# A change to a kernel

A Trainium2 kernel in raw Bass. Each change is traced through the code before it is run; then its result is given, and at the end why.

## The inputs

From the reference program:

~~~python
D_MODEL = 2048
BATCH = 1
SEQ = 256
DEPTH = 1
CHUNK = 64
MLSTM_HEADS = 8
MLSTM_WIDTH = D_MODEL
MLSTM_HEAD_DIM = MLSTM_WIDTH // MLSTM_HEADS
QK_CONV_WIDTH = 4
POOL_GROUPS = 4
POOL_WIDTH = D_MODEL // 2
POOL_GROUP_DIM = POOL_WIDTH // POOL_GROUPS
POOL_WINDOWS = (2, 4, 8, 16)
RMS_EPS = 1e-6
IN_SPLITS = (MLSTM_WIDTH, MLSTM_WIDTH, MLSTM_WIDTH, MLSTM_WIDTH, MLSTM_WIDTH,
             MLSTM_HEADS, MLSTM_HEADS, POOL_WIDTH, POOL_WIDTH, D_MODEL, D_MODEL)
IN_WIDTH = 5 * MLSTM_WIDTH + 2 * MLSTM_HEADS + 2 * POOL_WIDTH + 2 * D_MODEL
N_META = 16
D_MIX = D_MODEL
Q_BLOCK = 128
ROPE_THETA = 10000.0
A_HEADS = 8
A_QK_DIM = 64
A_V_DIM = 2 * A_QK_DIM
A_WIDTH = A_HEADS * A_V_DIM
B_HEADS = 8
B_Q_LORA = 512
B_KV_LORA = 256
B_NOPE = 128
B_ROPE = 64
B_V_DIM = 128
B_WIDTH = B_HEADS * B_V_DIM
A_Q_COLS = A_HEADS * 2 * A_QK_DIM
A_K_COLS = A_HEADS * 2 * A_QK_DIM
A_V_COLS = A_WIDTH
A_G_COLS = A_WIDTH
B_CQ_COLS = B_Q_LORA
B_CKV_COLS = B_KV_LORA
def setup_inputs(seed=0):
    out = dict(first_inputs(seed))
    for name, value in second_inputs(seed + 1).items():
        if name != "x":
            out[name + "_2"] = value
    return out
def setup_inputs(seed=0):
    import zlib
    import numpy as np
    out = dict(_drawn_inputs(seed))
    spreads = {}
    factors = {'mlstm_i_bias': 64.0,
     'qk_conv_b': 8.0,
     'mlstm_norm_w': 2.725,
     'attn_norm_w_2': 6.274,
     'diff_lambda_2': 2.871,
     'diff_subln_w_2': 32.357,
     'mla_q_norm_w_2': 8.0,
     'mla_kv_norm_w_2': 8.0,
     'final_norm_w_2': 8.195}
    for name, (base, spread) in spreads.items():
        noise = np.random.default_rng([zlib.crc32(name.encode()), seed]).standard_normal(out[name].shape)
        drawn = base * np.exp(spread * noise) if base else spread * noise
        out[name] = jnp.asarray(drawn.astype(out[name].dtype))
    for name, factor in factors.items():
        out[name] = (out[name] * factor).astype(out[name].dtype)
    return out
~~~

## The kernel

This version passes the check below. Parts that the changes do not touch are left out, as marked.

~~~python
import math
import numpy as np
import concourse.bass as bass
from concourse import mybir
F32 = mybir.dt.float32
F32R = mybir.dt.float32r
ACT = mybir.ActivationFunctionType
ALU = mybir.AluOpType
AX = mybir.AxisListType
P = 128
D = 2048
S = 256
META = 16
L2 = S + META
KC = D // P
TOK = S // P
H = 8
HD = D // H
VW = HD + 1
EPS = 1e-6
LAM0 = 0.8 - 0.6 * math.exp(-0.3 * 0)
MLA_SCALE = (128 + 64) ** -0.5
COLS = 512
SLOT_KC = 2
SLOT = SLOT_KC * COLS
RING = 4
LEAD = 3
GROUP = KC // SLOT_KC
STAGES = (
    ("QK", ("qk", "qk"), 4),
    ("V", ("v", "v"), 2),
    ("OZ", ("o", "z"), 4),
# ... lines 33 to 39 stand in the diff
    ("UQ", ("uq", "uq", "ur"), 1),
    ("UKV", ("uk", "uk", "uv", "uv"), 1),
# ... lines 42 to 47 left out
def first_slots():
    at, out = 0, {}
    for name, kinds, times in STAGES:
        out[name] = at
# ... lines 52 to 57 stand in the diff
    return n // RING if isinstance(n, int) else (n - r) // RING
def align(n):
    return n + -n % 32
def packed(parts):
    at, out = 0, {}
    for name, n in parts:
        out[name] = (at, at + n)
        at += n
# ... lines 66 to 77 stand in the diff
    R_X, R_C, R_Y, R_Z, R_V, R_T = 49152, 83968, 116736, 149504, 165888, 182336
    KB4 = 4096
    def sb(name, shape, dt, offset):
        return nc.alloc_sbuf_tensor_at(name, shape, dt, offset=BASE + offset)
# ... lines 82 to 84 left out
    xh = sb("xh", [P, KC, S], F32R, R_X)
    xl = sb("xl", [P, KC, S], F32R, R_X + 16384)
# ... lines 87 to 89 left out
    xn = sb("xn", [P, TOK, D], F32, R_Y)
    xsq = sb("xsq", [P, TOK, D], F32, R_C)
# ... lines 92 to 97 left out
    dmat = sb("dmat", [P, 384], F32, R_Z + 3584)
    pt = sb("pt", [P, 384], F32, R_Z + 5120)
# ... lines 100 to 109 stand in the diff
    wa = sb("wa", [P, 4, META + S], F32, R_C + 4352)
    wb = sb("wb", [P, 4, META + S], F32, R_C + 8704)
# ... lines 112 to 116 left out
    T3 = T2 + align(4 * SMALL_W)
# ... lines 118 to 123 stand in the diff
    x2l = sb("x2l", [P, KC, L2], F32R, R_X + 17408)
# ... lines 125 to 127 left out
    metat = sb("metat", [P, KC, META], F32, R_V + 8192)
    aq = sb("aq", [P, H, S], F32, R_C)
    ak = sb("ak", [P, H, L2], F32, R_C + 8192)
# ... lines 131 to 138 left out
    ckvn = sb("ckvn", [P, 3, 384], F32, R_Z)
# ... lines 140 to 142 left out
    cqh = sb("cqh", [P, 4, S], F32R, R_V)
    cql = sb("cql", [P, 4, S], F32R, R_V + 4096)
# ... lines 145 to 154 left out
    pm = [sb(f"pm{b}", [P, KEYS], F32, W3 + 1664 * b) for b in range(2)]
# ... lines 156 to 161 left out
    ps = nc.alloc_psum_tensor("ps", [P, 8, 512], F32)
    def sm(name, a=0, n=None):
        lo, hi = SMALL[name]
        return small[:, lo + a:lo + a + (n or hi - lo - a)]
    def cn(name, a=0, n=None, p=P):
        lo, hi = CONST[name]
        return const[0:p, lo + a:lo + a + (n or hi - lo - a)]
    ident = cn("ident")
    def spread(ap, n):
        return ap.unsqueeze(2).to_broadcast([ap.shape[0], ap.shape[1], n])
    on = sb("on", [P, TOK, D], F32, R_Z)
    postw = sb("postw", [P, D], F32, R_X)
    xr = sb("xr", [P, TOK, D], F32, R_Y)
    sems = {}
    def sem(name):
        if name not in sems:
            sems[name] = ctx.enter_context(nc.semaphore(name))
        return sems[name]
# ... lines 180 to 183 left out
    psum_free = [sem("psum_free0"), sem("psum_free1")]
    def wait(eng, s, v):
        if not isinstance(v, int) or v > 0:
            eng.wait_ge(s, v)
    def group_numbers():
        at, outp = 0, {}
        for name, kinds, times in STAGES:
# ... lines 191 to 193 left out
    FIRST_G = group_numbers()
    def pe_group(pe, n, frees, out_at, moving, tiles, tokens, ring=0, kcs=KC, cols=COLS, before=None,
                 chunk=lambda kc: kc):
        hi, lo = moving
        for k in range(kcs // SLOT_KC):
# ... lines 199 to 208 stand in the diff
                kc = chunk(kc)
# ... lines 210 to 215 stand in the diff
                else:
                    two = tokens.stop - tokens.start <= S
# ... lines 218 to 223 stand in the diff
                                  skip_group_check=True)
                        last = pe.matmul(out_at(j), wl[r][:, c, f], hi[:, kc, tokens], start=False, stop=z,
                                         skip_group_check=True)
            last.then_inc(slots_done, 1)
    def half_bank(parity):
        return lambda j: ps[:, 2 * parity + j // 2, (j % 2) * S:(j % 2) * S + S]
    def whole_bank(first, width=COLS):
        return lambda m: ps[:, first + m, 0:width]
    def banks(parity):
        return ps[:, 2 * parity:2 * parity + 2, :].rearrange("p b (j s) -> p (b j) s", j=2)
# ... lines 234 to 241 stand in the diff
                                      sem("v_done"))
# ... lines 243 to 251 left out
    s_wosq, s_on, s_post, s_xr = sem("out_squares"), sem("out_scaled"), sem("post_w_in"), sem("x_again")
    s_t1, s_t2, s_x1, s_t3 = sem("tail_mean"), sem("tail_rstd"), sem("x1_done"), sem("tail")
    s_out = sem("stored")
    s_meta, s_mss, s_mms, s_mrs, s_mn, s_mt, s_mtc = (sem("meta_in"), sem("meta_squares"), sem("meta_mean"),
                                                      sem("meta_rstd"), sem("meta_normed"), sem("meta_turned"),
                                                      sem("meta_kept"))
    s_xkept, s_ss2, s_ms2, s_rs2, s_xs, s_xt2, s_xf2, s_xh2, s_xl2 = (
        sem("x1_kept"), sem("x1_squares"), sem("x1_mean"), sem("x1_rstd"), sem("x1_normed"), sem("x2_turned"),
        sem("x2_scaled"), sem("x2_high"), sem("x2_low"))
    s_ckc, s_cks, s_ckm, s_ckr, s_ckn, s_ckt, s_krs, s_krm, s_ckl, s_kpe = (
        sem("ckv_copied"), sem("ckv_squares"), sem("ckv_mean"), sem("ckv_rstd"), sem("ckv_normed"),
        sem("ckv_turned"), sem("kr_kept"), sem("kr_rotated"), sem("ckv_low"), sem("kpe_done"))
# ... lines 264 to 271 stand in the diff
        "queries", "scores_d", "scores_m", "max_d", "exp_d", "mix", "max_m", "exp_m", "turned_d", "kept_d",
        "sums_d", "squares", "mean", "rstd", "scale", "normed_d", "back_d", "out_d", "turned_m", "kept_m",
        "sums_m", "inverse_m", "normed_m", "back_m", "out_m")}
    s_og, s_oh, s_ol, s_fin, s_x1r, s_yn, s_ysq, s_t4, s_t5, s_t6 = (
        sem("out_gated"), sem("out_high"), sem("out_low"), sem("final_w_in"), sem("x1_back"), sem("y_summed"),
        sem("y_squares"), sem("y_mean"), sem("y_rstd"), sem("y_scaled"))
# ... lines 278 to 280 left out
    def _(sp):
        for m in range(TOK):
# ... lines 283 to 289 stand in the diff
        with sp.Fori(1, SLOTS // RING) as i:
            for r in range(RING):
                sp.wait_ge(split_done, i * RING + (r - RING + 1))
# ... lines 293 to 302 left out
        sp.wait_ge(s_xkept, 16)
        sp.wait_ge(s_out, 4 * 16)
    @block.tensor
# ... lines 306 to 321 stand in the diff
            off = 0
# ... lines 323 to 329 stand in the diff
                off += slots_of(kind)
        X, Y, Z = (xh, xl), (yh, yl), (zh, zl)
        def x_there(j, kind, k):
            pe.wait_ge(s_xl, (k * SLOT_KC + SLOT_KC - 1) // 4 + 1)
# ... lines 334 to 353 stand in the diff
            for m in range(TOK):
                last = turn(ps[:, 6, 16 * w + 8 * m:16 * w + 8 * m + 8], rows[:, row, m * P:(m + 1) * P], H)
# ... lines 356 to 416 left out
        uses = [FIRST_G["CKQ"] // 2, FIRST_G["CKQ"] // 2]
        X2 = (x2h, x2l)
        xtok = [slice(META, META + P), slice(META + P, L2)]
        pe.wait_ge(psum_free[0], uses[0])
# ... lines 421 to 445 stand in the diff
# ... lines 446 to 471 left out
        for stage in ("AK", "AV"):
            for j in range(2):
                pe_group(pe, FIRST[stage] + j * GROUP, both(), whole_bank(0, L2), X2, None, slice(0, L2),
# ... lines 475 to 486 stand in the diff
        n = FIRST["UKV"]
# ... lines 488 to 534 left out
        def quarter(p, k, odd):
# ... lines 536 to 557 left out
            if k == 3 and here:
# ... lines 559 to 562 left out
# ... lines 563 to 571 stand in the diff
        gate_group(3)
        for j in range(4):
            def out_there(k):
                if j == 0:
# ... lines 576 to 582 stand in the diff
        prev = None
        for name, kinds, times in STAGES:
# ... lines 585 to 617 left out
    def _(act):
        def drain():
            act.drain()
        def split(n, r):
            act.wait_ge(raw_in[r], 16 * slot_turn(n, r) + 16)
            wait(act, slots_done, n - RING + 1)
            act.activation(wh[r][:, :, :], raw[r][:, :, :], ACT.Copy).then_inc(wh_done, 1)
        act.sem_inc(s_htc, 1)
# ... lines 626 to 634 stand in the diff
        act.activation(wgh[:, :, :], wg[:, :, :], ACT.Copy).then_inc(s_wgh, 1)
        def evac(kind, k, i, j, done):
# ... lines 637 to 689 left out
            if kind == "wo" and k == 0:
# ... lines 691 to 693 left out
                for m in range(TOK):
                    last = act.activation(ps[:, 4 + m, :], ps[:, 2 * j + m, :], ACT.Square,
                                          accum_out=stat[:, 12 + 4 * m + q:13 + 4 * m + q])
                    drain()
# ... lines 698 to 714 stand in the diff
                act.drain().then_inc(s_cqs, 1)
# ... lines 716 to 724 stand in the diff
                act.wait_ge(slots_done, done)
                to = aq if kind == "aq" else qn
                act.activation(to[:, 4 * j:4 * j + 4, :], banks(j), ACT.Copy).then_inc(psum_free[j], 1)
            if kind == "ur" and k == 0:
                act.wait_ge(slots_done, done)
                act.activation(work[1][:, :, :], banks(0), ACT.Copy)
                act.drain().then_inc(psum_free[0], 1)
                act.sem_inc(s_qpr, 1)
            if kind == "uv" and k == 0:
# ... lines 734 to 743 stand in the diff
                act.activation(work[0][:, :, :], gates[:, bass.ds(i * 4, 4), :], ACT.Sigmoid).then_inc(s_gs, 1)
            if kind == "w2" and k == 1:
                q = i * 2 + j
                act.wait_ge(s_yn, q + 1)
# ... lines 748 to 801 left out
        def attend(kind, k, i, j):
# ... lines 803 to 814 left out
            for turn, b in enumerate(OUT_ORDER):
                if isinstance(i, int) and (kind, k, i, j) == HIGH_AT[turn]:
                    act.wait_ge(s_og, turn + 1)
# ... lines 818 to 825 stand in the diff
                act.activation(rows[:, 1, :], rows[:, 1, :], ACT.Ln, bias=1.0).then_inc(s_gact, 1)
            if kind == "v" and i == 1 and j == 0 and k == 5:
                act.wait_ge(s_gB, 1)
                act.activation(rows[:, 2, :], rows[:, 2, :], ACT.Exp, scale=-1.0).then_inc(s_gthr, 1)
            if kind in ("o", "z"):
# ... lines 831 to 840 left out
                if k == 7:
                    act.wait_ge(s_ht, h + 1)
                    wait(act, s_y, i)
# ... lines 844 to 852 stand in the diff
                act.activation(x2h[:, 4 * b:4 * b + 4, META:L2], x2f[b % 2][:, :, :], ACT.Copy).then_inc(s_xh2, 1)
        run(act, split, evac, attend, {"CKQ": between})
    @block.vector
    def _(dve):
        tt, ts, stt = dve.tensor_tensor, dve.tensor_scalar, dve.scalar_tensor_tensor
        def drain():
            dve.drain()
        def split(n, r):
            dve.wait_ge(wh_done, n + 1)
            tt(wl[r][:, :, :], raw[r][:, :, :], wh[r][:, :, :].bitcast(F32), ALU.subtract).then_inc(split_done, 1)
        dve.wait_ge(s_ss, 1)
# ... lines 864 to 874 stand in the diff
            tt(xl[:, 4 * b:4 * b + 4, :], xf[b % 2][:, :, :], xh[:, 4 * b:4 * b + 4, :].bitcast(F32),
               ALU.subtract).then_inc(s_xl, 1)
        for b in range(4):
            dve.wait_ge(s_xt, b + 1)
            if b >= 2:
                dve.wait_ge(s_xl, b - 1)
            w = sm("norm_pre", 4 * b, 4)
            tt(xf[b % 2][:, :, :], ps[:, 2 * b:2 * b + 2, :].rearrange("p b (j s) -> p (b j) s", j=2), spread(w, S),
# ... lines 883 to 888 stand in the diff
        def split_high_low(hi, lo, src, s):
            dve.tensor_copy(hi, src)
            drain()
            tt(lo, src, hi.bitcast(F32), ALU.subtract).then_inc(s, 1)
        def evac(kind, k, i, j, done):
# ... lines 894 to 986 left out
# ... lines 987 to 992 stand in the diff
                   postw[:, c].unsqueeze(1).to_broadcast([P, TOK, COLS]), ALU.mult).then_inc(psum_free[j], 1)
            if kind == "ckv":
# ... lines 995 to 1025 left out
        def quarter(p, k, odd):
# ... lines 1027 to 1030 left out
            if k == 0:
# ... lines 1032 to 1035 left out
                if here:
# ... lines 1037 to 1041 left out
                    for t, (lo, w) in enumerate(segs):
# ... lines 1043 to 1056 stand in the diff
                    dve.reciprocal(stat[:, b + 12:b + 16], stat[:, b + 8:b + 12])
# ... lines 1058 to 1066 left out
                if first >= 1:
                    dve.wait_ge(pair["back_m"], p)
                    dve.tensor_copy(oall[:, bass.ds(p + H - 1, 1), :].rearrange("p o s -> p (o s)"),
                                    ps[:, 6, 0:S]).then_inc(pair["out_m"], 1)
# ... lines 1071 to 1076 stand in the diff
            if k == 3 and here:
                dve.wait_ge(pair["squares"], p + 1)
                ts(stat[:, b + 20:b + 22], stat[:, b + 18:b + 20], 1.0 / P, EPS, ALU.mult, ALU.add).then_inc(
                    pair["mean"], 1)
        def attend(kind, k, i, j):
# ... lines 1082 to 1134 left out
            if kind == "aq" and k == 5:
# ... lines 1136 to 1138 left out
                c = slice(j * COLS, (j + 1) * COLS)
# ... lines 1140 to 1146 stand in the diff
                   cn("sin", META, S).unsqueeze(1).to_broadcast(wide), ALU.mult)
                tt(qp[:, :, :], work[1][:, :, :], cn("cos", META, S).unsqueeze(1).to_broadcast(wide), ALU.mult)
                drain()
                tt(qp[:, :, :], qp[:, :, :], work[2][:, :, :], ALU.add).then_inc(s_qp, 1)
# ... lines 1151 to 1154 left out
            for turn, b in enumerate(OUT_ORDER):
                c = slice(4 * b, 4 * b + 4)
                if isinstance(i, int) and (kind, k, i, j) == HIGH_AT[turn]:
# ... lines 1158 to 1160 left out
                    dve.wait_ge(s_oh, turn + 1)
# ... lines 1162 to 1171 stand in the diff
                drain()
# ... lines 1173 to 1185 left out
            if kind in ("o", "z"):
# ... lines 1187 to 1211 left out
                if k == 6:
# ... lines 1213 to 1215 left out
                    for m in range(TOK):
# ... lines 1217 to 1240 stand in the diff
                   x2h[:, 4 * b:4 * b + 4, META:L2].bitcast(F32), ALU.subtract).then_inc(s_xl2, 1)
            for b in range(4):
                dve.wait_ge(s_xt2, b + 1)
# ... lines 1244 to 1260 left out
                op0=ALU.mult, op1=ALU.mult).then_inc(s_t6, 1)
# ... lines 1262 to 1269 stand in the diff
        def set_down(h):
            e = const[0:H, h:h + 1] if isinstance(h, int) else const[0:H, bass.ds(h, 1)]
            pool.tensor_tensor(mrow[:, :], rows[:, 0, :], e.to_broadcast([H, S]), ALU.mult).then_inc(s_kst, 1)
            pool.tensor_copy(kst[:, :, :], qk[:, bass.ds(h * 2 + KC, 2), :]).then_inc(s_kst, 1)
# ... lines 1274 to 1287 left out
        pool.wait_ge(slots_done, FIRST["WO"])
        pool.dma_start(postw[:, :], post_w).then_inc(s_post, 16)
# ... lines 1290 to 1308 stand in the diff
            pool.drain()
# ... lines 1310 to 1317 left out
        def pair_rstd(p, odd):
            b = 64 + 40 * odd
# ... lines 1320 to 1326 stand in the diff
        set_queries(0)
# ... lines 1328 to 1348 left out
def small_array(v):
    a = np.zeros((P, SMALL_W), np.float32)
    def put(name, m):
        lo, hi = SMALL[name]
        a[:m.shape[0], lo:hi] = m
# ... lines 1354 to 1360 left out
    put("kvnorm", v["mla_kv_norm_w_2"].reshape(2, P).T)
# ... lines 1362 to 1368 stand in the diff
    def put(name, m):
        lo, hi = CONST[name]
        a[:m.shape[0], lo:hi] = m
# ... lines 1372 to 1385 left out
    put("slope", np.tile(slopes, (P, 1)))
    half = 32
    ang = (np.arange(L2, dtype=np.float32)[None, :]
           * (np.float32(10000.0) ** (-np.arange(half, dtype=np.float32) / half))[:, None]).astype(np.float32)
    put("cos", np.tile(np.cos(ang), (4, 1)))
    put("sin", np.tile(np.sin(ang), (4, 1)))
    r = np.zeros((P, P))
    for b in (0, 64):
        for f in range(half):
# ... lines 1395 to 1401 stand in the diff
        k, n = w.shape
        return w.reshape(k // (SLOT_KC * P), SLOT_KC, P, n // COLS, COLS).transpose(3, 0, 2, 1, 4)
    w_in, w2 = v["w_in"].reshape(D, -1), v["w_in_2"].reshape(D, -1)
# ... lines 1405 to 1408 left out
    wo = groups(v["w_out"].reshape(D, D))
    aq, ak, av, ag = (groups(w2[:, i * 1024:(i + 1) * 1024]) for i in range(4))
    cq, bg = groups(w2[:, 4096:4608]), groups(w2[:, 4928:5952])
    kr = w2[:, 4864:4928]
    ckv = groups(np.concatenate([w2[:, 4608:4864], kr, kr, np.zeros((D, 128), w2.dtype)], 1))
    uq = v["w_uq_2"].reshape(512, H, 192)
    uqn, uqr = groups(uq[:, :, :P].reshape(512, 1024)), groups(uq[:, :, P:].reshape(512, 512))
    ukv = v["w_ukv_2"].reshape(256, H, 2, P)
    uk, uv = groups(ukv[:, :, 0].reshape(256, 1024)), groups(ukv[:, :, 1].reshape(256, 1024))
    w2o = groups(v["w_out_2"].reshape(4, D // 4, D)[list(OUT_ORDER)].reshape(D, D))
    order = [*q, *k, *vv]
    for i in range(4):
        order += [o[i], z[i]]
    for i in range(2):
# ... lines 1423 to 1429 stand in the diff
# ... lines 1430 to 1432 left out
    w_in = v["w_in"].reshape(D, -1)
    arrays = {
# ... lines 1435 to 1441 stand in the diff
        "post_w": np.tile(v["norm_post_w"].reshape(1, D), (P, 1)),
        "final_w": np.tile(v["final_norm_w_2"].reshape(1, D), (P, 1)),
# ... lines 1444 to 1452 left out
~~~

## The check

Each version is built for the chip and then run in the instruction-level simulator with its race detector on. The run must end, and the outputs must be finite and agree with the reference within bounds. A version can fail by a data race, a semaphore race, a deadlock, NaN or inf, wrong values, a read of memory that it has not written, or a refusal by the build. The simulator fills memory that was never written with NaN and refuses most reads of bytes that still belong to an earlier tile.

## Change 1, to the kernel above

~~~diff
--- before.py
+++ after.py
@@ -33,7 +33,7 @@
     ("UZ", ("u", "zb"), 2),
     ("MG", ("ga", "pa", "gb", "pb"), 4),
     ("WO", ("wo", "wo"), 2),
-    ("CKQ", ("ckv", "cq"), 1),
+    ("CKQ", ("cq", "ckv"), 1),
     ("AK", ("ak", "ak"), 1),
     ("AV", ("av", "av"), 1),
     ("AQ", ("aq", "aq"), 1),
@@ -52,6 +52,7 @@
         at += times * sum(map(slots_of, kinds))
     return out, at
 FIRST, SLOTS = first_slots()
+GATE_W = 32 + H
 OUT_ORDER = (0, 2, 1, 3)
 HIGH_AT = (("g", 4, 3, 0), ("g", 5, 3, 0), ("w2", 2, 0, 0), ("w2", 3, 0, 0))
 def slot_turn(n, r):
@@ -66,12 +67,12 @@
     return out, at
 SMALL, SMALL_W = packed((
     ("norm_pre", 16), ("conv_w", 128), ("conv_b", 32), ("mnorm", 16), ("pscale", 8), ("attn_norm", 16),
-    ("qnorm", 4), ("kvnorm", 2), ("subln", 1), ("ibias", 1), ("fbias", 1), ("lambda", 256)))
+    ("qnorm", 4), ("kvnorm", 2), ("subln", 1), ("ibias", 1), ("fbias", 1), ("lambda", 256), ("half", 4)))
 K0 = 144
 KEYS = K0 + L2
 CONST, CONST_W = packed((
     ("ident", 128), ("ones", 128), ("dmask", 384), ("inv", 64), ("rel", KEYS), ("cmask", KEYS),
-    ("slope", 8), ("cos", L2), ("sin", L2), ("rot", 128), ("half", 4)))
+    ("slope", 8), ("cos", L2), ("sin", L2), ("rot", 128)))
 def build_program(nc, ctx, x, meta, w_stream, w_gates, pool_w, small_in, const_in, post_w, final_w, out):
     x1_dram = nc.dram_tensor("x1_kept", (P, TOK, D), F32, kind="Internal").ap()
     BASE = 16512
@@ -100,10 +101,9 @@
     hn = sb("hn", [P, TOK, HD], F32, R_Z + 6656)
     mrow = sb("mrow", [H, S], F32, R_Z + 8704)
     rows = sb("rows", [H, 6, S], F32, R_Z + 9728)
-    wg = sb("wg", [P, KC, 2 * H], F32, R_Z)
-    wgh = sb("wgh", [P, KC, 2 * H], F32R, R_Z + 1024)
-    wgl = sb("wgl", [P, KC, 2 * H], F32R, R_Z + 2048)
-    gsb = sb("gsb", [P, TOK, 2 * H], F32, R_Z + 3072)
+    wg = sb("wg", [P, KC, GATE_W], F32, R_Z)
+    wgh = sb("wgh", [P, KC, GATE_W], F32R, R_Z + 4 * KC * GATE_W)
+    wgl = sb("wgl", [P, KC, GATE_W], F32R, R_Z + 8 * KC * GATE_W)
     mh = sb("mh", [P, KC, S], F32R, R_C)
     ml = sb("ml", [P, KC, S], F32R, R_C + 16384)
     upad = sb("upad", [P, 4, META + S], F32, R_C)
@@ -118,6 +118,7 @@
     const = sb("const", [P, CONST_W], F32, T3)
     T4 = T3 + align(4 * CONST_W)
     cqn = sb("cqn", [P, TOK, COLS], F32, R_T)
+    diag = sb("diag", [P, TOK, P], F32, R_T + 2 * 4352)
     sqs = sb("sqs", [P, COLS], F32, R_T + 4352)
     stat = sb("stat", [P, 144], F32, T4)
     x2h = sb("x2h", [P, KC, L2], F32R, R_X)
@@ -199,10 +200,12 @@
             if before:
                 before(k)
             wait(pe, split_done, n + k + 1)
-            if k == 0:
-                for s, v in frees:
-                    wait(pe, s, v)
             r = (ring + k) % RING
+            def free(c, at):
+                if k == 0 and c == 0:
+                    for s, v, o in frees:
+                        if o == at:
+                            wait(pe, s, v)
             for c in range(SLOT_KC):
                 kc = k * SLOT_KC + c
                 a, z = kc == 0, kc == kcs - 1
@@ -210,6 +213,7 @@
                 if tiles:
                     for m, t in enumerate(tiles):
                         o = out_at(m)
+                        free(c, m)
                         pe.matmul(o, hi[:, kc, t], wh[r][:, c, 0:cols], start=a, stop=False)
                         pe.matmul(o, hi[:, kc, t], wl[r][:, c, 0:cols], start=False, stop=False)
                         last = pe.matmul(o, lo[:, kc, t], wh[r][:, c, 0:cols], start=False, stop=z)
@@ -218,6 +222,7 @@
                     for j in range(4):
                         f = slice(j * P, (j + 1) * P)
                         st = a and (j % 2 == 0 or not two)
+                        free(c, j)
                         pe.matmul(out_at(j), wh[r][:, c, f], hi[:, kc, tokens], start=st, stop=False,
                                   skip_group_check=True)
                         pe.matmul(out_at(j), wh[r][:, c, f], lo[:, kc, tokens], start=False, stop=False,
@@ -234,8 +239,7 @@
     s_x, s_small, s_const, s_wg = [sem("x_in0"), sem("x_in1")], sem("small_in"), sem("const_in"), sem("wg_in")
     s_ss, s_ms, s_rstd, s_xn = sem("x_squares"), sem("x_mean"), sem("x_rstd"), sem("x_normed")
     s_xt, s_xf, s_xh, s_xl = sem("x_turned"), sem("x_scaled"), sem("x_high"), sem("x_low")
-    s_wgh, s_wgl, s_gmm, s_gsb, s_grow = (sem("gate_w_high"), sem("gate_w_low"), sem("gate_sums"),
-                                          sem("gate_copied"), sem("gate_rows"))
+    s_wgh, s_wgl, s_gmm, s_grow = sem("gate_w_high"), sem("gate_w_low"), sem("gate_sums"), sem("gate_rows")
     s_gact, s_gB, s_gthr, s_gT, s_gcol = (sem("gate_log"), sem("gate_scanned"), sem("gate_bound"),
                                           sem("gate_turned"), sem("gate_columns"))
     s_acc, s_conv, s_sg, s_qk, s_v = (sem("conv_first"), sem("conv_done"), sem("conv_sigmoid"), sem("qk_done"),
@@ -264,8 +268,7 @@
     s_cqs, s_cqm, s_cqr, s_cqn, s_cqt, s_cql = (sem("cq_squares"), sem("cq_mean"), sem("cq_rstd"),
                                                 sem("cq_normed"), sem("cq_turned"), sem("cq_low"))
     s_avt, s_avm, s_avn = sem("av_kept"), sem("av_turned"), sem("av_done")
-    s_qpr, s_qpm, s_qp, s_k2, s_l1, s_l2, s_lam = (sem("qp_raw"), sem("qp_rotated"), sem("qp_done"),
-                                                   sem("second_kept"), sem("lambda_sums"), sem("lambda_exp"),
+    s_qpr, s_qpm, s_qp, s_l1, s_l2, s_lam = (sem("qp_raw"), sem("qp_rotated"), sem("qp_done"), sem("lambda_sums"), sem("lambda_exp"),
                                                    sem("lambda_done"))
     s_gsum, s_gs, s_gate = sem("gate_summed"), sem("gate_sigmoid"), sem("gate_done")
     pair = {name: sem("pair_" + name) for name in (
@@ -283,7 +286,7 @@
             sp.dma_start(xn[:, m, :], x[m * P:(m + 1) * P, :]).then_inc(s_x[m], 16)
             if m == 0:
                 sp.dma_start(small[:, :], small_in).then_inc(s_small, 16)
-                sp.dma_start(const[:, :], const_in).then_inc(s_const, 16)
+        sp.dma_start(const[:, :], const_in).then_inc(s_const, 16)
         for n in range(RING):
             sp.dma_start(raw[n][:, :, :], w_stream[n]).then_inc(raw_in[n], 16)
         sp.dma_start(wg[:, :, :], w_gates).then_inc(s_wg, 16)
@@ -306,16 +309,15 @@
     def _(pe):
         def turn(o, i, n=P):
             return pe.transpose(o, i, ident[0:n, 0:n])
-        wait(pe, s_const, 16)
-        for b in range(4):
-            for j in range(4):
-                for m in range(TOK):
-                    if b == 0 and j == 0:
-                        pe.wait_ge(s_xn, m + 1)
-                    f = (4 * b + j) * P
-                    last = turn(ps[:, 2 * b + j // 2, (j % 2) * S + m * P:(j % 2) * S + (m + 1) * P],
-                                xn[:, m, f:f + P])
-            last.then_inc(s_xt, 1)
+        def by_feature(rows_, made, s):
+            for m in range(TOK):
+                pe.wait_ge(made, m + 1)
+                for c in range(KC):
+                    last = pe.matmul(ps[:, c // 2, (c % 2) * S + m * P:(c % 2) * S + (m + 1) * P],
+                                     rows_[:, m, c * P:(c + 1) * P], diag[:, m, :], start=True, stop=True)
+                    if m == TOK - 1 and c % 4 == 3:
+                        last.then_inc(s, 1)
+        by_feature(xn, s_xn, s_xt)
         def groups(name, i, moving, token_kinds=(), before=None):
             kinds = dict((a, b) for a, b, _ in STAGES)[name]
             per = sum(map(slots_of, kinds))
@@ -323,7 +325,7 @@
             for j, kind in enumerate(kinds):
                 by_token = kind in token_kinds
                 pe_group(pe, FIRST[name] + i * per + off,
-                         [(psum_free[j % 2], FIRST_G[name] // 2 + i * (len(kinds) // 2) + j // 2)],
+                         [(psum_free[j % 2], FIRST_G[name] // 2 + i * (len(kinds) // 2) + j // 2, 0)],
                          whole_bank(2 * (j % 2)) if by_token else half_bank(j % 2), moving[kind],
                          [slice(m * P, (m + 1) * P) for m in range(TOK)] if by_token else None, slice(0, S),
                          kcs=slots_of(kind) * SLOT_KC, before=before and (lambda k, j=j, kind=kind: before(j, kind, k)))
@@ -334,20 +336,13 @@
         with pe.Fori(0, 4) as i:
             groups("QK", i, {"qk": X}, before=x_there)
         pe.wait_ge(s_wgl, 1)
-        for m in range(TOK):
-            t = slice(m * P, (m + 1) * P)
-            for kc in range(KC):
-                o = ps[:, 4, m * 16:m * 16 + 16]
-                pe.matmul(o, xh[:, kc, t], wgh[:, kc, :], start=kc == 0, stop=False)
-                pe.matmul(o, xh[:, kc, t], wgl[:, kc, :], start=False, stop=False)
-                last = pe.matmul(o, xl[:, kc, t], wgh[:, kc, :], start=False, stop=kc == KC - 1)
+        for kc in range(KC):
+            o = ps[0:GATE_W, 4, 0:S]
+            pe.matmul(o, wgh[:, kc, :], xh[:, kc, :], start=kc == 0, stop=False)
+            pe.matmul(o, wgl[:, kc, :], xh[:, kc, :], start=False, stop=False)
+            last = pe.matmul(o, wgh[:, kc, :], xl[:, kc, :], start=False, stop=kc == KC - 1)
         last.then_inc(s_gmm, 1)
         groups("V", 0, {"v": X}, token_kinds=("v",))
-        pe.wait_ge(s_gsb, 1)
-        for w in range(2):
-            for m in range(TOK):
-                last = turn(ps[0:H, 5, w * S + m * P:w * S + (m + 1) * P], gsb[:, m, w * H:(w + 1) * H])
-        last.then_inc(s_grow, 1)
         groups("V", 1, {"v": X}, token_kinds=("v",))
         pe.wait_ge(s_gthr, 1)
         for w, row in enumerate((4, 2)):
@@ -421,25 +416,19 @@
         pe.wait_ge(psum_free[1], uses[1])
         pe.wait_ge(s_mtc, 1)
         pe.wait_ge(s_wosq, 4)
-        for m in range(TOK):
-            pe.wait_ge(s_xs, m + 1)
-            for c in range(KC):
-                last = turn(ps[:, c // 2, (c % 2) * S + m * P:(c % 2) * S + (m + 1) * P], on[:, m, c * P:(c + 1) * P])
-                if m == TOK - 1 and c % 4 == 3:
-                    last.then_inc(s_xt2, 1)
+        by_feature(xr, s_xs, s_xt2)
         def x2_there(k):
             pe.wait_ge(s_xl2, (k * SLOT_KC + SLOT_KC - 1) // 4 + 1)
         def both():
-            return [(psum_free[0], uses[0]), (psum_free[1], uses[1])]
+            return [(psum_free[0], uses[0], 0), (psum_free[1], uses[1], 2)]
         def used(*parities):
             for parity in parities:
                 uses[parity] += 1
         n = FIRST["CKQ"]
-        pe.wait_ge(s_xl2, 4)
-        pe_group(pe, n, [(psum_free[0], uses[0])], lambda m: ps[:, (0, 1, 4)[m], 0:384], X2,
+        pe_group(pe, n, [(psum_free[0], uses[0], 0)], whole_bank(0), X2, xtok, None, before=x2_there)
+        used(0)
+        pe_group(pe, n + GROUP, [(psum_free[1], uses[1], 0)], whole_bank(2, 384), X2,
                  [slice(0, P), slice(P, 2 * P), slice(L2 - P, L2)], None, cols=384)
-        used(0)
-        pe_group(pe, n + GROUP, [(psum_free[1], uses[1])], whole_bank(2), X2, xtok, None)
         used(1)
         def second(stage, j, k):
             if stage == "AK" and j == 1 and k == 2:
@@ -475,12 +464,12 @@
                          before=lambda k: second(stage, j, k))
                 used(0, 1)
         for j in range(2):
-            pe_group(pe, FIRST["AQ"] + j * GROUP, [(psum_free[j], uses[j])], half_bank(j), X2, None,
+            pe_group(pe, FIRST["AQ"] + j * GROUP, [(psum_free[j], uses[j], 0)], half_bank(j), X2, None,
                      slice(META, L2), before=lambda k: second("AQ", j, k))
             used(j)
         n = FIRST["UQ"]
         for j in range(3):
-            pe_group(pe, n, [(psum_free[j % 2], uses[j % 2])], half_bank(j % 2), (cqh, cql), None, slice(0, S),
+            pe_group(pe, n, [(psum_free[j % 2], uses[j % 2], 0)], half_bank(j % 2), (cqh, cql), None, slice(0, S),
                      kcs=4, ring=n % RING)
             used(j % 2)
             n += 2
@@ -563,9 +552,11 @@
                 pe.wait_ge(pair["exp_m"], p + 1)
                 turned(pm[odd], pair["turned_m"])
         def gate_group(q):
-            pe_group(pe, FIRST["G"] + q * GROUP, [(s_gsum, q)] if not isinstance(q, int) or q else both(),
+            pe_group(pe, FIRST["G"] + q * GROUP, [(s_gsum, q, 0)] if not isinstance(q, int) or q else [],
                      half_bank(0), X2, None, slice(META, L2), ring=FIRST["G"] % RING,
                      before=lambda k: quarter(q * 2 + k // 4, k % 4, k // 4))
+        pe.wait_ge(psum_free[0], uses[0])
+        pe.wait_ge(psum_free[1], uses[1])
         gate_group(0)
         with pe.Fori(1, 3) as q:
             gate_group(q)
@@ -576,7 +567,7 @@
                     if k < 2:
                         quarter(H, k, 0)
                     pe.wait_ge(s_ol, k // 2 + 1)
-            pe_group(pe, FIRST["W2"] + j * GROUP, [(s_yn, j - 1)] if j >= 2 else [(s_gsum, 4)],
+            pe_group(pe, FIRST["W2"] + j * GROUP, [(s_yn, j - 1, 0)] if j >= 2 else [(s_gsum, 4, 0)],
                      whole_bank(2 * (j % 2)), (oh, ol), [slice(0, P), slice(P, S)], None,
                      ring=FIRST["W2"] % RING, before=out_there, chunk=lambda kc: OUT_ORDER[kc // 4] * 4 + kc % 4)
     def run(eng, split, evac, attend, breaks):
@@ -626,9 +617,9 @@
         for m in range(TOK):
             act.wait_ge(s_x[m], 16)
             act.activation(xsq[:, m, :], xn[:, m, :], ACT.Square, accum_out=stat[:, m:m + 1]).then_inc(s_ss, 1)
-        for n in range(LEAD):
-            split(n, n)
         for b in range(4):
+            if b < LEAD:
+                split(b, b)
             act.wait_ge(s_xf, b + 1)
             act.activation(xh[:, 4 * b:4 * b + 4, :], xf[b % 2][:, :, :], ACT.Copy).then_inc(s_xh, 1)
         act.wait_ge(s_wg, 16)
@@ -698,17 +689,16 @@
                 act.drain().then_inc(s_wosq, 1)
             if kind == "ckv" and k == 0:
                 act.wait_ge(slots_done, done)
-                act.activation(ckvn[:, 0:2, :], ps[:, 0:2, 0:384], ACT.Copy)
-                act.activation(ckvn[:, 2, :], ps[:, 4, 0:384], ACT.Copy)
-                act.drain().then_inc(psum_free[0], 1)
+                act.activation(ckvn[:, :, :], ps[:, 2:5, 0:384], ACT.Copy)
+                act.drain().then_inc(psum_free[1], 1)
                 for m in range(3):
                     act.activation(sqs[:, 0:S], ckvn[:, m, 0:S], ACT.Square, accum_out=stat[:, 30 + m:31 + m])
                     drain()
                 act.drain().then_inc(s_cks, 1)
             if kind == "cq" and k == 0:
                 act.wait_ge(slots_done, done)
-                act.activation(cqn[:, :, :], ps[:, 2:4, :], ACT.Copy)
-                act.drain().then_inc(psum_free[1], 1)
+                act.activation(cqn[:, :, :], ps[:, 0:2, :], ACT.Copy)
+                act.drain().then_inc(psum_free[0], 1)
                 for m in range(TOK):
                     act.activation(sqs[:, :], cqn[:, m, :], ACT.Square, accum_out=stat[:, 36 + m:37 + m])
                     drain()
@@ -716,9 +706,9 @@
             if kind in ("ak", "av", "uk") and k == 0:
                 act.wait_ge(slots_done, done)
                 to = {"ak": ak, "av": avt, "uk": kn}[kind]
-                act.activation(to[:, 4 * j:4 * j + 4, :], ps[:, 0:4, 0:L2], ACT.Copy)
-                act.drain().then_inc(psum_free[0], 1)
-                act.sem_inc(psum_free[1], 1)
+                for b in range(2):
+                    act.activation(to[:, 4 * j + 2 * b:4 * j + 2 * b + 2, :], ps[:, 2 * b:2 * b + 2, 0:L2], ACT.Copy)
+                    act.drain().then_inc(psum_free[b], 1)
                 if kind == "av":
                     act.sem_inc(s_avt, 1)
             if kind in ("aq", "uq") and k == 0:
@@ -734,10 +724,9 @@
                 act.wait_ge(slots_done, done)
                 c = slice((j - 2) * COLS, (j - 1) * COLS)
                 act.activation(vbn[:, 0:2, c], ps[:, 0:2, :], ACT.Copy)
+                act.drain().then_inc(psum_free[0], 1)
                 act.activation(vbn[0:META, 2, c], ps[0:META, 2, :], ACT.Copy)
-                act.drain().then_inc(psum_free[0], 1)
-                act.sem_inc(psum_free[1], 1)
-                act.sem_inc(s_k2, 1)
+                act.drain().then_inc(psum_free[1], 1)
             if kind == "g" and k == 2:
                 act.wait_ge(s_gsum, i + 1)
                 wait(act, s_gate, i)
@@ -818,8 +807,8 @@
                     act.activation(oh[:, 4 * b:4 * b + 4, :], gates[:, 4 * b:4 * b + 4, :], ACT.Copy).then_inc(s_oh, 1)
             if kind == "v" and i == 1 and j == 0 and k == 2:
                 act.wait_ge(s_grow, 1)
-                act.activation(rows[:, 0, :], ps[0:H, 5, 0:S], ACT.Identity, bias=sm("ibias")[0:H, :])
-                act.activation(rows[:, 1, :], ps[0:H, 5, S:2 * S], ACT.Abs, bias=sm("fbias")[0:H, :])
+                act.activation(rows[:, 0, :], rows[:, 0, :], ACT.Identity, bias=sm("ibias")[0:H, :])
+                act.activation(rows[:, 1, :], rows[:, 5, :], ACT.Abs, bias=sm("fbias")[0:H, :])
                 drain()
                 act.activation(rows[:, 1, :], rows[:, 1, :], ACT.Exp, scale=-1.0)
                 drain()
@@ -844,9 +833,10 @@
                     act.activation(work[3][:, 2 * j:2 * j + 2, :],
                                    ps[:, 4, :].rearrange("p (a s) -> p a s", a=2), ACT.Copy).then_inc(s_htc, 1)
         def between():
-            for m in range(TOK):
-                act.wait_ge(s_x1, m + 1)
-                act.activation(xsq[:, 0, :], xr[:, m, :], ACT.Square, accum_out=stat[:, 26 + m:27 + m])
+            for c in range(4):
+                m, q = c // 2, slice(c % 2 * 1024, c % 2 * 1024 + 1024)
+                act.wait_ge(s_x1, c + 1)
+                act.activation(xsq[:, m, q], xr[:, m, q], ACT.Square, scale=D ** -0.5, accum_out=stat[:, 44 + c:45 + c])
                 act.drain().then_inc(s_ss2, 1)
             for b in range(4):
                 act.wait_ge(s_xf2, b + 1)
@@ -864,11 +854,10 @@
         for m in range(TOK):
             dve.wait_ge(s_ss, m + 1)
             ts(stat[:, m:m + 1], stat[:, m:m + 1], 1.0 / D, EPS, ALU.mult, ALU.add).then_inc(s_ms, 1)
+        dve.wait_ge(s_const, 16)
         for m in range(TOK):
             dve.wait_ge(s_rstd, m + 1)
-            ts(xn[:, m, :], xn[:, m, :], stat[:, 2 + m:3 + m], None, ALU.mult).then_inc(s_xn, 1)
-        for n in range(LEAD):
-            split(n, n)
+            ts(diag[:, m, :], ident, stat[:, 2 + m:3 + m], None, ALU.mult).then_inc(s_xn, 1)
         dve.wait_ge(s_small, 16)
         def x_low(b):
             dve.wait_ge(s_xh, b + 1)
@@ -883,6 +872,8 @@
                ALU.mult).then_inc(s_xf, 1)
             if b >= 1:
                 x_low(b - 1)
+            if b < LEAD:
+                split(b, b)
         x_low(3)
         dve.wait_ge(s_wgh, 1)
         tt(wgl[:, :, :], wg[:, :, :], wgh[:, :, :].bitcast(F32), ALU.subtract).then_inc(s_wgl, 1)
@@ -987,6 +978,10 @@
             if kind == "wo" and k == 1:
                 q = i * 2 + j
                 dve.wait_ge(s_wosq, q + 1)
+                if q == 3:
+                    dve.tensor_reduce(stat[:, 20:22], stat[:, 12:20].rearrange("p (m q) -> p m q", m=2), AX.X, ALU.add)
+                    drain()
+                    ts(stat[:, 20:22], stat[:, 20:22], 1.0 / D, EPS, ALU.mult, ALU.add).then_inc(s_t1, 1)
                 dve.wait_ge(s_post, 16)
                 c = slice(q * COLS, (q + 1) * COLS)
                 tt(on[:, :, c], ps[:, 2 * j:2 * j + 2, :],
@@ -1043,14 +1038,6 @@
                         dve.tensor_reduce(stat[:, b + 2 * t:b + 2 * t + 2], sbd[:, :, lo:lo + w], AX.X, ALU.max)
                     drain()
                     ts(stat[:, b + 4:b + 8], stat[:, b:b + 4], -0.125, None, ALU.mult).then_inc(pair["max_d"], 1)
-                    dve.wait_ge(pair["scores_m"], p + 1)
-                    tt(pm[odd][:, :], ps[:, 4, 0:KEYS], cn("cmask"), ALU.add)
-                    drain()
-                    for t, (lo, w) in enumerate(segs):
-                        dve.tensor_reduce(stat[:, b + 26 + t:b + 27 + t], pm[odd][:, lo:lo + w], AX.X, ALU.max)
-                    drain()
-                    ts(stat[:, b + 28:b + 30], stat[:, b + 26:b + 28], -MLA_SCALE, None, ALU.mult).then_inc(
-                        pair["max_m"], 1)
             if k == 1:
                 if here:
                     dve.wait_ge(pair["exp_d"], p + 1)
@@ -1071,6 +1058,15 @@
                     dve.wait_ge(pair["back_d"], p)
                     ts(oall[:, bass.ds(p - 1, 1), :].rearrange("p o s -> p (o s)"), ps[:, 7, 0:S], sm("subln"), 0.8,
                        ALU.mult, ALU.mult).then_inc(pair["out_d"], 1)
+                if here:
+                    dve.wait_ge(pair["scores_m"], p + 1)
+                    tt(pm[odd][:, :], ps[:, 4, 0:KEYS], cn("cmask"), ALU.add)
+                    drain()
+                    for t, (lo, w) in enumerate(segs):
+                        dve.tensor_reduce(stat[:, b + 26 + t:b + 27 + t], pm[odd][:, lo:lo + w], AX.X, ALU.max)
+                    drain()
+                    ts(stat[:, b + 28:b + 30], stat[:, b + 26:b + 28], -MLA_SCALE, None, ALU.mult).then_inc(
+                        pair["max_m"], 1)
             if k == 2 and here:
                 dve.wait_ge(pair["exp_m"], p + 1)
                 dve.reciprocal(stat[:, b + 32:b + 34], stat[:, b + 30:b + 32]).then_inc(pair["inverse_m"], 1)
@@ -1140,7 +1136,7 @@
                 dve.tensor_copy(avn[:, 0:2, c], ps[:, 4:6, :])
                 dve.tensor_copy(avn[0:META, 2, c], ps[0:META, 6, :])
                 dve.drain().then_inc(s_avn, 1)
-            if kind == "uv" and j == 2 and k == 0:
+            if kind == "uk" and j == 1 and k == 0:
                 dve.wait_ge(s_qpm, 1)
                 wide = [P, 4, S]
                 tt(work[2][:, :, :], ps[:, 4:6, :].rearrange("p b (j s) -> p (b j) s", j=2),
@@ -1162,10 +1158,13 @@
                     tt(ol[:, c, :], gates[:, c, :], oh[:, c, :].bitcast(F32), ALU.subtract).then_inc(s_ol, 1)
             if kind == "v" and i == 0 and j == 0 and k == 2:
                 dve.wait_ge(s_gmm, 1)
-                dve.tensor_copy(gsb[:, :, :], ps[:, 4, 0:32].rearrange("p (m g) -> p m g", m=2)).then_inc(s_gsb, 1)
+                dve.tensor_copy(rows[:, 0, :], ps[0:H, 4, 0:S])
+                dve.tensor_copy(rows[:, 5, :], ps[32:GATE_W, 4, 0:S])
+                dve.drain().then_inc(s_grow, 1)
             if kind == "v" and i == 1 and j == 0 and k == 3:
                 dve.wait_ge(s_gact, 1)
-                ts(rows[:, 2, :], ps[0:H, 5, S:2 * S], sm("fbias")[0:H, :], 0.0, ALU.add, ALU.min)
+                ts(rows[:, 2, :], rows[:, 5, :], sm("fbias")[0:H, :], 0.0, ALU.add, ALU.min)
+                drain()
                 dve.memset(rows[:, 5, :], 0.0)
                 drain()
                 tt(rows[:, 2, :], rows[:, 2, :], rows[:, 1, :], ALU.subtract)
@@ -1217,24 +1216,23 @@
                         ts(hn[:, m, :], ps[:, 6 + m, 0:HD], stat[:, 10 + m:11 + m], None, ALU.mult)
                     dve.drain().then_inc(s_hn, 1)
         def between():
+            dve.wait_ge(s_xr, 16)
+            dve.wait_ge(s_t2, 1)
             drain()
-            dve.wait_ge(s_wosq, 4)
-            dve.tensor_reduce(stat[:, 20:22], stat[:, 12:20].rearrange("p (m q) -> p m q", m=2), AX.X, ALU.add)
-            drain()
-            ts(stat[:, 20:22], stat[:, 20:22], 1.0 / D, EPS, ALU.mult, ALU.add).then_inc(s_t1, 1)
-            dve.wait_ge(s_t2, 1)
-            dve.wait_ge(s_xr, 16)
+            for c in range(4):
+                m, q = c // 2, slice(c % 2 * 1024, c % 2 * 1024 + 1024)
+                stt(out=xr[:, m, q], in0=on[:, m, q], scalar=stat[:, 22 + m:23 + m], in1=xr[:, m, q],
+                    op0=ALU.mult, op1=ALU.add).then_inc(s_x1, 1)
             for m in range(TOK):
-                stt(out=xr[:, m, :], in0=on[:, m, :], scalar=stat[:, 22 + m:23 + m], in1=xr[:, m, :],
-                    op0=ALU.mult, op1=ALU.add).then_inc(s_x1, 1)
-            dve.tensor_copy(x2h[:, :, 0:META], metat[:, :, :])
-            drain()
-            tt(x2l[:, :, 0:META], metat[:, :, :], x2h[:, :, 0:META].bitcast(F32), ALU.subtract)
-            for m in range(TOK):
-                dve.wait_ge(s_ss2, m + 1)
-                ts(stat[:, 26 + m:27 + m], stat[:, 26 + m:27 + m], 1.0 / D, EPS, ALU.mult, ALU.add).then_inc(s_ms2, 1)
+                dve.wait_ge(s_ss2, 2 * m + 2)
+                ts(stat[:, 26 + m:27 + m], stat[:, 44 + 2 * m:45 + 2 * m], stat[:, 45 + 2 * m:46 + 2 * m], EPS,
+                   ALU.add, ALU.add).then_inc(s_ms2, 1)
+                if m == 0:
+                    dve.tensor_copy(x2h[:, :, 0:META], metat[:, :, :])
+                    drain()
+                    tt(x2l[:, :, 0:META], metat[:, :, :], x2h[:, :, 0:META].bitcast(F32), ALU.subtract)
                 dve.wait_ge(s_rs2, m + 1)
-                ts(on[:, m, :], xr[:, m, :], stat[:, 28 + m:29 + m], None, ALU.mult).then_inc(s_xs, 1)
+                ts(diag[:, m, :], ident, stat[:, 28 + m:29 + m], None, ALU.mult).then_inc(s_xs, 1)
             def low(b):
                 dve.wait_ge(s_xh2, b + 1)
                 tt(x2l[:, 4 * b:4 * b + 4, META:L2], x2f[b % 2][:, :, :],
@@ -1262,8 +1260,8 @@
     @block.gpsimd
     def _(pool):
         pool.memset(vn[:, :, :].rearrange("p m (h d) -> p m h d", h=H)[:, :, :, HD:VW], 1.0).then_inc(s_one, 1)
-        half = cn("half", 0, 2)
-        pool.wait_ge(s_const, 16)
+        half = sm("half", 0, 2)
+        pool.wait_ge(s_small, 16)
         for m in range(TOK):
             pool.wait_ge(s_ms, m + 1)
             pool.tensor_tensor(stat[:, 2 + m:3 + m], stat[:, m:m + 1], half[:, 0:1], ALU.pow).then_inc(s_rstd, 1)
@@ -1290,19 +1288,19 @@
         pool.dma_start(xr[:, :, :], x.rearrange("(m p) d -> p m d", p=P)).then_inc(s_xr, 16)
         pool.dma_start(metan[:, :], meta).then_inc(s_meta, 16)
         pool.wait_ge(s_mms, 1)
-        pool.tensor_tensor(stat[0:META, 25:26], stat[0:META, 24:25], cn("half", 0, 1, META), ALU.pow).then_inc(s_mrs, 1)
+        pool.tensor_tensor(stat[0:META, 25:26], stat[0:META, 24:25], sm("half", 0, 1)[0:META, :], ALU.pow).then_inc(s_mrs, 1)
         pool.wait_ge(s_t1, 1)
         pool.tensor_tensor(stat[:, 22:24], stat[:, 20:22], half, ALU.pow).then_inc(s_t2, 1)
         for m in range(TOK):
             pool.wait_ge(s_ms2, m + 1)
             pool.tensor_tensor(stat[:, 28 + m:29 + m], stat[:, 26 + m:27 + m], half[:, 0:1], ALU.pow).then_inc(s_rs2, 1)
-        pool.wait_ge(s_x1, 2)
+        pool.wait_ge(s_x1, 4)
         pool.dma_start(x1_dram, xr[:, :, :]).then_inc(s_xkept, 16)
-        const3 = cn("half", 0, 3)
+        const3 = sm("half", 0, 3)
+        pool.wait_ge(s_cqm, 1)
+        pool.tensor_tensor(stat[:, 38:40], stat[:, 36:38], half, ALU.pow).then_inc(s_cqr, 1)
         pool.wait_ge(s_ckm, 1)
         pool.tensor_tensor(stat[:, 33:36], stat[:, 30:33], const3, ALU.pow).then_inc(s_ckr, 1)
-        pool.wait_ge(s_cqm, 1)
-        pool.tensor_tensor(stat[:, 38:40], stat[:, 36:38], half, ALU.pow).then_inc(s_cqr, 1)
         def set_queries(p):
             pool.tensor_copy(qst[1][:, :], qn[:, bass.ds(p, 1), :].rearrange("p o s -> p (o s)")).then_inc(
                 pair["queries"], 1)
@@ -1320,7 +1318,6 @@
             pool.wait_ge(pair["mean"], p + 1)
             pool.tensor_tensor(stat[:, b + 22:b + 24], stat[:, b + 20:b + 22], half, ALU.pow).then_inc(pair["rstd"], 1)
         pool.wait_ge(s_qp, 1)
-        pool.wait_ge(s_k2, 2)
         pool.memset(qhalf[0][64:P, :], 0.0)
         pool.memset(qhalf[1][0:64, :], 0.0)
         pool.drain()
@@ -1362,7 +1359,13 @@
     put("subln", v["diff_subln_w_2"].reshape(1, P).T)
     put("ibias", v["mlstm_i_bias"].reshape(1, H).T)
     put("fbias", v["mlstm_f_bias"].reshape(1, H).T)
+    put("half", np.full((P, 4), -0.5))
     put("lambda", np.tile(v["diff_lambda_2"].reshape(1, 256), (P, 1)))
+    return a
+def gates_array(w):
+    a = np.zeros((P, KC, GATE_W), np.float32)
+    w = w.reshape(KC, P, 2 * H).transpose(1, 0, 2)
+    a[:, :, 0:H], a[:, :, 32:GATE_W] = w[:, :, 0:H], w[:, :, H:]
     return a
 def const_array():
     a = np.zeros((P, CONST_W), np.float32)
@@ -1395,7 +1398,6 @@
             r[b + half + f, b + f] = -1.0
             r[b + f, b + half + f] = 1.0
     put("rot", r)
-    put("half", np.full((P, 4), -0.5))
     return a
 def stream_array(v):
     def groups(w):
@@ -1423,7 +1425,7 @@
         order += [u[i], zb[i]]
     for i in range(4):
         order += [ga[i], pa[i], gb[i], pb[i]]
-    order += [*wo, *ckv, *cq, *ak, *av, *aq, *uqn, *uqr, *uk, *uv, *ag, *bg, *w2o]
+    order += [*wo, *cq, *ckv, *ak, *av, *aq, *uqn, *uqr, *uk, *uv, *ag, *bg, *w2o]
     return np.concatenate(order)
 def kernel(**v):
     from contextlib import ExitStack
@@ -1435,7 +1437,7 @@
         "x": v["x"].reshape(S, D),
         "meta": v["meta_tokens_2"],
         "w_stream": stream_array(v),
-        "w_gates": np.ascontiguousarray(w_in[:, 5 * D:5 * D + 2 * H].reshape(KC, P, 2 * H).transpose(1, 0, 2)),
+        "w_gates": gates_array(w_in[:, 5 * D:5 * D + 2 * H]),
         "pool_w": np.ascontiguousarray(v["pool_w"].reshape(4, 2, P, HD).transpose(2, 0, 1, 3).reshape(P, 8, HD)),
         "small": small_array(v),
         "const": const_array(),
~~~

### Trace

1. Hunks in order.
   - CKQ becomes ("cq", "ckv"). `GATE_W` = 40. "half" moves from const to small.
   - `wg`, `wgh`, `wgl` widen to 40 columns, `gsb` goes, and `diag` is added at R_T+8704.
   - `frees` gain a third member, waited inside `free(c, at)`.
   - `s_gsb`, `s_k2` go. The const DMA moves.
   - Both by-feature transposes become matmuls against `diag`. The gate sums become one [40, 256] group in bank 4.
   - cq uses banks 0-1 and ckv banks 2-4. `gate_group` waits move ahead.
   - Early splits interleave. The ak/av/uk and uv evacuations release each parity separately.
   - Gate rows come straight from PSUM. `between` works in four pieces with stat 44-47.
   - `s_t1` moves into the wo evacuation, and `max_m` moves to k == 1. The qp rotation is finished at uk j == 1. Pool order and host arrays follow.

2. Space. small goes from 470 to 474 words: 1888 to 1920 aligned bytes. const goes from 2220 to 2216 words: 8896 to 8864. T4 is unchanged.
   `wg` is 16*40*4 = 2560 bytes, so the three end at R_Z+7680, over `dmat` (3584), `pt` (5120) and `hn` (6656), but below `mrow` (8704) and `rows` (9728). Could an overlapped tile be written early? The printed `hn` write is in an o/z step, after V, while the gate matmuls precede V. The writers of `dmat` and `pt` are left out. `diag` takes 8704..9728 of R_T, past `cqn` (4096) and `sqs` (6400); the places of `work` and `xf` are left out.

3. First transpose. Out[f, t] = sum over p of `rows_[p, f] * diag[p, t]` = x[t, f]*rstd[t]: the normed transpose. Each 128-column piece is a single start/stop matmul. The Trainium skill (PSUM page) says first_mm clears bits and not data, so the four pieces of a bank stand together.
   `xn` is read raw: DMA, `s_x`, ACT square, `s_ss`, DVE, `s_ms`, Pool, `s_rstd`, DVE, `s_xn`, PE is one chain. DVE waits `s_const` before `ident`, so PE has const through `s_xn`. Pool's `half` is now in small and it waits `s_small`. At m = 1, c = 3, 7, 11, 15 give `s_xt` 1..4, and DVE's b reads banks 2b, 2b+1, already finished.

4. Early splits. ACT b = 0: split(0), then waits `s_xf` 1. DVE b = 0: writes xf, then split(0), which waits `wh_done` 1, given before ACT's wait. b = 1: ACT first gives s_xh 1, then split(1); DVE writes xf[1], x_low(0) needs s_xh 1, then split(1). b = 3 has no split. No cycle, and split_done reaches 3 as before.

5. Gates. `ps[0:40, 4, 0:256]` has one start at kc 0 and one stop at kc 15. Columns 0-7 are i gates and 32-39 f gates, as `gates_array` places them; the pad is zeros, and the DMA writes all of `wg`.
   DVE copies partitions 0-7 and 32-39 to rows 0 and 5. Each has one PSUM input starting on a quadrant, so no pair of SBUF inputs is concerned. `drain` carries `s_grow`.
   ACT waits `s_grow`, shifts row 0 in place and reads row 5 into row 1. DVE waits `s_gact`, reads row 5, drains, then memsets it. Does PE reuse bank 4 before DVE read it? V uses banks 0-3, and PE then waits `s_gthr`, which follows `s_gact` and `s_grow`.

6. `s_t1`. q = i*2+j; at q == 3 DVE waits `s_wosq` 4, so all of stat 12..19 is written. The neighbouring python slices built from q indicate a plain integer. `between` needs `on` complete, and it runs after that evacuation as its reads required already. No wait is lost.

7. `between`. Pieces c = 0..3 cover (m 0, 0:1024), (m 0, 1024:2048), (m 1, ...). ACT adds squares scaled by D**-0.5, so stat 44+45+EPS is mean plus EPS; `s_ss2` 2 and 4 cover both halves. Pool waits s_x1 4 before storing.
   `xsq` now spans R_C..R_C+16384, where `mh` lay. WO's reads of `mh` ended before `on` was complete. PE's `by_feature(xr, s_xs, ...)` reads `xr` after DVE's drained stt chain through `s_rs2`. Other uses of stat 44-47 are left out.

8. CKQ. cq k = 0 waits `s_xl2` 1: x2 chunk 0 is ready and banks 0-1 have been read by DVE. k = 7 waits (15//4)+1 = 4. ckv follows in PE order, so bank 4 has been read. META columns are written at m == 0, before any `s_xl2`.
   ACT frees parity 0 for cq and parity 1 for ckv, matching `uses`. Pool takes cq's mean before ckv's, as DVE meets them. The stream is reordered alike. `cqn` over R_T is written after the cq group, hence after all low parts.

9. Split frees. For AK, j = 0 waits psum_free[0] and j = 2 waits psum_free[1]; ACT releases banks 0-1 and then 2-3, each after a drain. uv has tiles on banks 0, 1, 2: m = 2 waits parity 1, and ACT releases it after copying bank 2. `free` acts only at k == 0, c == 0, so once per tile. AQ, UQ, the G groups after the first, and W2 carry 0 and wait at their first output.

10. Removed `s_k2`. Pool used it before `qhalf` and `qst`, so PE's first scores inherited uv completion. Is `vbn` or `kn` now read early? PE waits psum_free[0] and [1] at their final uses before gate_group(0), and those follow the uk and uv drains. `qn` reaches Pool through ACT's drain, `s_qpr`, PE, `s_qpm`, DVE and `s_qp`. Whether `qhalf` shares bytes with a UKV operand is left out.

11. qp at uk j = 1. DVE waits `s_qpm` earlier. With LEAD 3, the splits made before this wait reach two slots beyond its step, covering the rest of the four-slot UKV stage, and ACT's evacuations do not wait on DVE here. The printed lines form no cycle; the place of the rotation in PE is left out.

12. `max_m` at k == 1. DVE now serves `exp_d` and `back_d` before reading bank 4. Can ACT wait `max_m` ahead of `exp_d`, or PE overwrite bank 4 on an earlier k == 1 signal? Those lines are left out. In the printed ones `exp_m` is needed by DVE at k == 2 and by PE at k == 3, both after the new place.

13. Weighing. No printed line gives a certain fault. The riskiest new accesses are the scores once protected by `s_k2`, closed by the two `pe.wait_ge(psum_free[...])` lines before `gate_group(0)`, and the later bank 4 read, which rests partly on unprinted lines. A residual race or alias there is the main alternative. The forecast is a pass.

Verdict before the run: it passes the check (chance of passing: 75 in 100).

### Result

The version passed the check.

## Why change 1 passed

A near version failed with a data race:

~~~text
PsumBankConflict: PSUM bank conflict (core 0): PE WRITE(ps) and the earlier DVE READ(ps) both use PSUM bank 4, partitions 0-31, and nothing orders them: the earlier instruction is DVE instruction #660 and engine PE is only synchronized with DVE instructions through #659.
Prior Instruction I-10266 : DVE TensorTensor wait:S[x2_low]>=1 out=[dt.float32@x2f0_102_set:[[1024, 128], [1, 1024]]] in=[dt.float32@ps_set+2048:[[4096, 128], [1, 1024]], dt.float32@small_94_set+208:[[485, 128], [1, 4], [0, 256]]] op=AluOpType.mult  update:S[x2_scaled]++1
[cut]
~~~

From that version to this one (the hunks that bear on the fault; 5 others are left out):

~~~diff
--- before.py
+++ after.py
@@ -426,8 +426,8 @@
                 uses[parity] += 1
         n = FIRST["CKQ"]
-        pe_group(pe, n, [(psum_free[0], uses[0], 0)], lambda m: ps[:, (0, 1, 4)[m], 0:384], X2,
-                 [slice(0, P), slice(P, 2 * P), slice(L2 - P, L2)], None, cols=384, before=x2_there)
+        pe_group(pe, n, [(psum_free[0], uses[0], 0)], whole_bank(0), X2, xtok, None, before=x2_there)
         used(0)
-        pe_group(pe, n + GROUP, [(psum_free[1], uses[1], 0)], whole_bank(2), X2, xtok, None)
+        pe_group(pe, n + GROUP, [(psum_free[1], uses[1], 0)], whole_bank(2, 384), X2,
+                 [slice(0, P), slice(P, 2 * P), slice(L2 - P, L2)], None, cols=384)
         used(1)
         def second(stage, j, k):
~~~

The easiest place to break is the second-layer handover. PE starts projecting x2 while DVE still reads the turned x2 from PSUM. `x2_there(0)` waits only `s_xl2` 1, and DVE finishes `low(0)` before it reads banks 4 and 5 for b = 2.

In the near version the first group was ckv on banks `(0, 1, 4)[m]` with `before=x2_there`. Its m = 2 output writes bank 4 at k = 0. The message names that pair: a PE write to bank 4 against a DVE TensorTensor that waits `x2_low` >= 1 and reads `ps_set+2048` (2048/512 = bank 4).

Here the first group is cq on `whole_bank(0)`, banks 0-1, which DVE read before it made `s_xl2` 1. ckv takes banks 2-4 through `whole_bank(2, 384)` and follows cq in PE order. cq's k = 6 and 7 wait (13//4)+1 = (15//4)+1 = 4, after every such DVE read. The kernel before the change used banks 0, 1 and 4 safely because of `pe.wait_ge(s_xl2, 4)`.

The rule that two engines must not be unordered on one PSUM bank and quadrant comes from the message; the Trainium skill's PSUM page agrees.

On a chip. No chip run of this version is shown, and a pass in the simulator leaves that open.

The trace in hindsight. The forecast was right. Step 8 decided it: cq waits `s_xl2` 1 on banks 0-1, k = 7 waits 4, and ckv reaches bank 4 afterwards.

Step 2 is false: "small goes from 470 to 474 words: 1888 to 1920 aligned bytes". The parts sum to 481 and then 485 words (the near run's message prints row 485), 1952 aligned bytes both times. "T4 is unchanged" is false too: const falls from 8896 to 8864 bytes, so T4 drops by 32. Neither harms.

Step 13 ranks the `s_k2` removal and the attention's bank 4 read above the CKQ handover that broke in the near version. Steps 2, 7, 10, 11 and 12 rested partly on left-out lines. The pass settles their overlap, race and deadlock doubts for the simulator only.

To carry over. When a full wait before a matmul group is replaced by per-chunk waits, check each output bank written at the first chunk against the other engine's last read of that bank, not only whether the input chunk is ready.
